# A change to a kernel

A Trainium2 kernel in raw Bass. Each change is traced through the code before it is run; then its result is given, and at the end why.

## The inputs

From the reference program:

~~~python
D_MODEL = 1024
BATCH = 1
SEQ = 512
DEPTH = 2
GLA_HEADS = 4
GLA_DK = 64
GLA_DV = 128
GLA_GATE_RANK = 16
GLA_TAU = 16.0
GLA_CHUNK = 64
MLSTM_HEADS = 4
MLSTM_DH = 128
MLSTM_CONV = 4
MLSTM_CHUNK = 64
SB_HEADS = 8
SB_DH = 64
SB_BLOCK = 128
DIL_PAIRS = ((128, 1), (512, 4), (2048, 16))
DIL_HEADS_PER_GROUP = 4
DIL_DH = 64
DIL_HEADS = len(DIL_PAIRS) * DIL_HEADS_PER_GROUP
N_REL_BUCKETS = 32
REL_MAX_DIST = 2048
D_FF = ((8 * D_MODEL + 3 * 256 - 1) // (3 * 256)) * 256
LN_EPS = 1e-5
RES_ALPHA = (2 * DEPTH) ** 0.25
OUT_BETA = (8 * DEPTH) ** -0.25
ADA_SCALE = 0.1
NEG_INF = -1e30
N_EVEN = (DEPTH + 1) // 2
N_ODD = DEPTH // 2
GLA_QK = GLA_HEADS * GLA_DK
GLA_V = GLA_HEADS * GLA_DV
ML_W = MLSTM_HEADS * MLSTM_DH
AB_SPLITS = (GLA_QK, GLA_QK, GLA_V, GLA_V, GLA_GATE_RANK, 2 * ML_W, ML_W, MLSTM_HEADS, MLSTM_HEADS, ML_W)
AB_IN = sum(AB_SPLITS)
AB_OUT = GLA_V + ML_W
SB_W = SB_HEADS * SB_DH
DIL_W = DIL_HEADS * DIL_DH
CD_IN = sum(CD_SPLITS)
def setup_inputs(seed: int = 0) -> dict:
    key = jax.random.key(seed)
    ks = jax.random.split(key, 22)
    nrm = lambda k, shape, s: jax.random.normal(k, shape, jnp.float32) * s
    d = D_MODEL
    return {
        'x': nrm(ks[0], (BATCH, SEQ, d), 1.0),
        'c': nrm(ks[1], (BATCH, d), 1.0),
        'ada_w': nrm(ks[2], (DEPTH, d, 6 * d), ADA_SCALE * d ** -0.5),
        'ada_b': nrm(ks[3], (DEPTH, 6 * d), 0.01),
        'ln_g': 1.0 + nrm(ks[4], (DEPTH, 2, d), 0.02),
        'ln_b': nrm(ks[5], (DEPTH, 2, d), 0.02),
        'ab_w_in': nrm(ks[6], (N_EVEN, d, AB_IN), d ** -0.5),
        'gla_wa_up': nrm(ks[7], (N_EVEN, GLA_GATE_RANK, GLA_QK), GLA_GATE_RANK ** -0.5),
        'gla_ba': nrm(ks[8], (N_EVEN, GLA_QK), 0.1),
        'gla_norm_g': 1.0 + nrm(ks[9], (N_EVEN, GLA_V), 0.02),
        'ml_conv_w': nrm(ks[10], (N_EVEN, MLSTM_CONV, 2 * ML_W), MLSTM_CONV ** -0.5),
        'ml_conv_b': nrm(ks[11], (N_EVEN, 2 * ML_W), 0.01),
        'ml_b_i': nrm(ks[12], (N_EVEN, MLSTM_HEADS), 0.1),
        'ml_b_f': jnp.linspace(3.0, 6.0, MLSTM_HEADS)[None, :] + nrm(ks[13], (N_EVEN, MLSTM_HEADS), 0.1),
        'ml_norm_g': 1.0 + nrm(ks[14], (N_EVEN, ML_W), 0.02),
        'ab_w_out': nrm(ks[15], (N_EVEN, AB_OUT, d), OUT_BETA * AB_OUT ** -0.5),
        'cd_w_in': nrm(ks[16], (N_ODD, d, CD_IN), d ** -0.5),
        'rel_bias': nrm(ks[17], (N_REL_BUCKETS, DIL_HEADS), 0.5),
        'cd_w_out': nrm(ks[18], (N_ODD, CD_OUT, d), OUT_BETA * CD_OUT ** -0.5),
        'ffn_w1': nrm(ks[19], (DEPTH, d, D_FF), d ** -0.5),
        'ffn_w3': nrm(ks[20], (DEPTH, d, D_FF), d ** -0.5),
        'ffn_w2': nrm(ks[21], (DEPTH, D_FF, d), OUT_BETA * D_FF ** -0.5),
    }
def setup_inputs(seed=0):
    import zlib
    import numpy as np
    out = dict(_drawn_inputs(seed))
    spreads = {}
    factors = {'ada_b': 4.543,
     'gla_wa_up': 3.403,
     'gla_ba': 8.0,
     'gla_norm_g': 141.75,
     'ml_conv_b': 8.0,
     'ml_b_i': 200.0,
     'ml_norm_g': 155.636,
     'rel_bias': 4.95}
    for name, (base, spread) in spreads.items():
        noise = np.random.default_rng([zlib.crc32(name.encode()), seed]).standard_normal(out[name].shape)
        drawn = base * np.exp(spread * noise) if base else spread * noise
        out[name] = jnp.asarray(drawn.astype(out[name].dtype))
    for name, factor in factors.items():
        out[name] = (out[name] * factor).astype(out[name].dtype)
    return out
~~~

## The kernel

This version passes the check below. Parts that the changes do not touch are left out, as marked.

~~~python
from contextlib import ExitStack
import numpy as np
import concourse.bass as bass
from concourse import mybir
ALU = mybir.AluOpType
ACT = mybir.ActivationFunctionType
F32 = mybir.dt.float32
F32R = mybir.dt.float32r
U32 = mybir.dt.uint32
P = 128
D = 1024
S = 512
KC = D // P
TB = S // P
# ... lines 15 to 18 left out
ALPHA = 4 ** 0.25
EPS = 1e-5
TAU = 16.0
NEG = -1e30
SLOT = 1024
RAW = 4
RING = 4
CONV_RING = 6
DIL = ((128, 1), (512, 4), (2048, 16))
RES = 4
# ... lines 29 to 32 left out
def stage_table():
    table, n = {}, 0
    def add(name, count):
        nonlocal n
        table[name] = (n, count)
# ... lines 38 to 48 left out
    for layer in (0, 1):
# ... lines 50 to 58 left out
                add(f"out1{p}", 2)
        add(f"ffn{layer}", 4 * (FC // 2))
        for p in range(4):
# ... lines 62 to 71 stand in the diff
            n += STAGES[name][1]
        elif name[-1] == "0":
            table[wide] = (n, OUT_K[wide])
            n += OUT_K[wide]
    return table, n
SLOTS, N_USED = slot_table()
# ... lines 78 to 95 left out
C_N = 642
M_RESET, M_SEL, M_SAME, M_CAUSAL, M_WAUP = 0, 512, 1024, 1152, 1280
M_N = 1536
# ... lines 99 to 114 left out
V_C = 0
V_ADAB = V_C + KC
V_LNG = V_ADAB + 96
V_LNB = V_LNG + 32
V_BA = V_LNB + 32
# ... lines 120 to 124 left out
V_N = V_BF + 1
# ... lines 126 to 128 left out
def build_program(nc, wstream, astream, xT, vecs, const, const0, wa_up, dsel, rel, ln_rows, out):
    ctx = ExitStack()
    sems = {}
    def sem(name):
        if name not in sems:
            sems[name] = ctx.enter_context(nc.semaphore(name))
        return sems[name]
    place = [16512]
    def at(name, shape, dt=F32, offset=None):
        size = int(np.prod(shape[1:])) * 4
        size = (size + 31) // 32 * 32
        if offset is None:
            offset = place[0]
            place[0] += size
        return nc.alloc_sbuf_tensor_at(name, shape, dt, offset=offset)
    xa = at("xa", [P, KC, TB, P])
    x_in = xa[:].rearrange("q n t c -> q n (t c)")
    hi_at = place[0]
    h_hi = at("h_hi", [P, KC, S], F32R)
    h_lo = at("h_lo", [P, KC, S], F32R)
    raw = at("raw", [P, RAW, SLOT])
    w_hi = at("w_hi", [P, RING, SLOT], F32R)
    w_lo = at("w_lo", [P, RING, SLOT], F32R)
    ada_raw_at = place[0]
    ada_raw = at("ada_raw", [P, 2, SLOT])
    ada_acc = at("ada_acc", [P, SLOT])
    tmp = at("tmp", [P, 2, S])
    cst = at("cst", [P, C_N])
    vec = at("vec", [P, V_N])
    c_act = at("c_act", [P, KC])
    mod = at("mod", [P, 12, KC])
    scl = at("scl", [P, 4, KC])
    bia = at("bia", [P, 4, KC])
# ... lines 162 to 165 left out
    stats2 = at("stats2", [P, 16, 6])
    mv2 = at("mv2", [P, 16, 2])
    cols = at("cols", [P, 6, 16])
# ... lines 169 to 174 stand in the diff
        assert arena + (col + int(np.prod(shape[1:]))) * 4 <= 229344, (name, arena)
        return at(name, shape, dt, offset=arena + 4 * col)
    hid_hi = ar("hid_hi", [P, FC, S], 0, F32R)
    hid_lo = ar("hid_lo", [P, FC, S], FC * S, F32R)
    gate_mixer = ar("gate_mixer", [P, D], 8192)
# ... lines 180 to 186 stand in the diff
    vb = ar("vb", [P, TB, 4, 129], 6144)
    qk = ar("qk", [P, KC, S], 8208)
    q_in = ar("q_in", [P, 2, S], 12304)
# ... lines 190 to 195 left out
    t1, t2, t3, scan_b = (ar(n, [P, 2, S], 1024 * i) for i, n in enumerate(("gate_t1", "gate_t2", "gate_t3", "scan_b")))
    a_low = ar("a_low", [16, S], 18960)
# ... lines 198 to 202 left out
    mcon = ar("mcon", [P, M_N], 23008 - M_N)
# ... lines 204 to 224 left out
    ps = ctx.enter_context(nc.psum_tensor("ps", [P, 8, S], F32))
# ... lines 226 to 229 left out
    H_BASE = {"in": 0, "cat0": 8, "norm0": 16, "norm1": 32, "cat1": 48, "norm2": 54, "norm3": 0}
    full_count = [0]
    out_free = []
    uses = []
    where = {}
    def use(name, free, last_slot=None, own=1):
        i = len(uses)
        full = []
        for b in range(2):
            if b < own or last_slot is None:
                full_count[0] += 1
                full.append(("bank_full", full_count[0]))
            else:
                full.append(("slot_done", last_slot + 1))
# ... lines 244 to 252 stand in the diff
        use(name + "+", free1, last(name))
    def vgroup(name):
# ... lines 255 to 261 stand in the diff
    vgroup("vb")
    group("ra", [("ra_ready", 2)], [("ra_ready", 4)])
# ... lines 264 to 286 left out
    def pair(name):
        return 2 * uses[where[name]][0]
    def wait_full(eng, name, b):
        s, v = uses[where[name]][1][b]
        eng.wait_ge(sem(s), v)
    def wait_pair(eng, name):
        i = where[name]
        if i >= 2:
            for s, v in uses[i - 2][2]:
                eng.wait_ge(sem(s), v)
# ... lines 297 to 299 left out
    def tile_of(n, width=P):
        return slice(n * width, (n + 1) * width)
    eps_col = vec_eps[:]
# ... lines 303 to 306 left out
    AV_BANK = (7, 7, 7, 3)
# ... lines 308 to 310 left out
    v_dst = {
# ... lines 312 to 317 left out
    def v_src(name, tb):
        part, b = (name, tb) if tb < 2 else (name + "+", tb - 2)
        bank = ps[:, pair(part) + b, :]
        if name == "vb":
            return bank.rearrange("q (h d) -> q h d", h=4)
        if name[:2] == "vd":
            return (bank[:, 0:256] if name == "vd1" else bank).rearrange("q (a b d) -> q a b d", b=2, d=64)
        return bank
# ... lines 326 to 330 left out
        h, part = score_step(s)
# ... lines 332 to 358 left out
        return ps[:, 4 * hf + n // 2, 256 * (n % 2):256 * (n % 2) + 256]
    def gate_row(i):
# ... lines 361 to 366 stand in the diff
            return wstream[STAGES[name][0] + i]
        panel_size = len(panel_slots(OUT_K[name])) * P * SLOT
        start = (STAGES[name + "0"][0] + i // 4) * P * SLOT + i % 4 * 256
        return bass.AP(wstream.tensor, start, [[SLOT, P], [panel_size, 4], [1, 256]])
# ... lines 371 to 394 stand in the diff
            source = slot_source(s)
            dst = raw[:, s % RAW, :]
            if len(source.shape) == 3:
                dst = dst.rearrange("q (a x) -> q a x", a=4)
            sp.dma_start(dst, source).then_inc(sem(f"raw_landed{s % RAW}"), 16)
# ... lines 400 to 403 left out
        def gate_in(i):
            sp.wait_ge(sem(f"gate_stored{i}"), 16)
            sp.dma_start(gate_row(i).rearrange("q a b c -> q a (b c)"), bass.AP(row_dram.tensor, (6 + i) * D, [[0, P], [256, 4], [1, 256]])).then_inc(sem("gate_landed"), 16)
        def ln_in(i):
            sp.wait_ge(sem("ln_stored"), 32)
            sp.dma_start(ln_rows2[:], bass.AP(row_dram.tensor, i * D, [[0, P], [3 * D, 2], [1, D]])).then_inc(sem("ln_landed"), 16)
        def load_ada(i):
# ... lines 411 to 422 stand in the diff
                                 allow_slow_non_contiguous=True).then_inc(sem("ln_stored"), 16)
                gate_out(0)
        sp.wait_ge(sem("ml_s_full"), 4)
        sp.wait_ge(sem("num_full"), 4)
        gate_in(0)
        ln_in(0)
        for s in range(s0, s0 + 4):
            load(s)
        with sp.Fori(1, FC // 2) as j:
            for u in range(4):
                sp.wait_ge(sem("w_lo_ready"), 4 * j + (s0 + u - RAW + 1))
                sp.dma_start(raw[:, (s0 + u) % RAW, :], wstream[bass.ds(4 * j + (s0 + u + store_of("ffn0")), 1)].rearrange("s p n -> p (s n)")
                             ).then_inc(sem(f"raw_landed{(s0 + u) % RAW}"), 16)
                sp.wait_ge(sem("ada_step"), 4 * j + (36 + u - 1))
# ... lines 437 to 447 left out
                sp.wait_ge(sem("slot_done"), d0)
# ... lines 449 to 452 left out
        sp.wait_ge(sem("slot_done"), d0 + FC)
# ... lines 454 to 468 left out
                sp.wait_ge(sem("w_lo_ready"), 4 * j + (s1 + u - RAW + 1))
# ... lines 470 to 477 left out
                sp.wait_ge(sem("slot_done"), d1)
                gate_in(3)
                sp.dma_start(rows_gb[:], ln_rows).then_inc(sem("in_rows"), 16)
        for tb in range(TB):
# ... lines 482 to 485 left out
    def _(pool):
# ... lines 487 to 489 left out
                                    ALU.subtract).then_inc(sem("w_lo_ready"), 1)
# ... lines 491 to 497 left out
    def _(act):
# ... lines 499 to 502 left out
                act.wait_ge(sem("slot_done"), s - RING + 1)
            nc.scalar.activation(w_hi[:, slot, :], raw[:, slot, :], ACT.Copy).then_inc(sem("w_hi_ready"), 1)
        def hi_until(n):
            for s in range(done[0], min(n, N_USED)):
                to_hi(s, s % RING, s >= RING)
            done[0] = max(done[0], min(n, N_USED))
        def ahead(name):
            hi_until(SLOTS[name][0] + SLOTS[name][1] + RING - 1)
        def hi_of_chunk(e, n):
            act.wait_ge(sem("h_tmp_ready"), e + 1)
            nc.scalar.activation(h_hi[:, n, :], tmp[:, e % 2, :], ACT.Copy).then_inc(sem("h_hi_ready"), 1)
        def warm_sqrt():
# ... lines 515 to 525 stand in the diff
        def v_blocks(name, dst):
            for tb in (0, 2):
# ... lines 528 to 533 stand in the diff
        nc.scalar.preload_act_table_set("natural_log_exp_and_others")
        act.wait_ge(sem("row_step"), 2)
# ... lines 536 to 543 stand in the diff
            nc.scalar.activation(t1[:, p, :], t1[:, p, :], ACT.Exp).then_inc(step, 1)
        for p in range(2):
            act.wait_ge(step, p + 1)
            nc.scalar.activation(t1[:, p, :], t1[:, p, :], ACT.Ln, bias=1.0).then_inc(step, 1)
        for p in range(2):
            act.wait_ge(prep, 2 * p + 6)
            nc.scalar.activation(t1[:, p, :], scan_b[:, p, :], ACT.Exp, scale=1 / TAU).then_inc(step, 1)
            nc.scalar.activation(dec[:, p, :], scan_b[:, p, CHUNK - 1::CHUNK], ACT.Exp, scale=1 / TAU)
            nc.scalar.activation(t3[:, p, :], scan_b[:, p, :], ACT.Exp, scale=-1 / TAU).then_inc(step, 1)
# ... lines 553 to 562 stand in the diff
            for b in range(2):
                ch = 2 * p + b
                wait_full(act, name, b)
                if ch >= CONV_RING:
                    act.wait_ge(sem("conv_done"), ch - CONV_RING + 1)
# ... lines 568 to 582 stand in the diff
            for i in range(4):
                hi_until(SLOTS[name][0] + i + RING)
                x_chunk((0 if name == "ra" else 4) + i)
            ahead(name)
            for tb in range(TB):
                part, b = (name, tb) if tb < 2 else (name + "+", tb - 2)
                wait_full(act, part, b)
                nc.scalar.activation(og[:, tb, col:col + S], ps[:, pair(part) + b, :], func).then_inc(sem(f"{name}_ready"), 1)
# ... lines 591 to 593 left out
        def ml_weights(h):
# ... lines 595 to 599 left out
            for j in range(TB):
                bias = a_col[:, j * 4 + h:j * 4 + h + 1]
# ... lines 602 to 628 left out
            act.wait_ge(sem("h_tmp_ready"), e + 1)
# ... lines 630 to 656 left out
        def ffn(layer):
            s0 = SLOTS[f"ffn{layer}"][0]
            f0 = uses[where[f"gate{layer}_0"]][1][0][1]
            gate = pair(f"gate{layer}_0")
            def step(j, first=False):
# ... lines 662 to 664 left out
                    act.wait_ge(*((sem("bank_full"), 2 * j + f0) if b == 0 else (sem("slot_done"), 4 * j + (s0 + 2))))
                    if first:
                        act.wait_ge(sem("h_ready"), H_BASE[f"norm{2 * layer}"] + 2 * KC)
# ... lines 668 to 683 left out
        def qk_panel(part):
# ... lines 685 to 687 left out
            src = ps[:, pair(part), :]
# ... lines 689 to 694 left out
        for part in ("qc0", "qc1", "kc0", "kc1"):
# ... lines 696 to 718 left out
        for i, part in enumerate(FILL):
# ... lines 720 to 726 left out
                act.wait_ge(sem("ada_step"), 12 * KC)
# ... lines 728 to 740 left out
        def dil_exp(h, kind):
            act.wait_ge(sem("nm_ready"), 1)
            for t in range(TB):
                i = nc.scalar.activation(lgs[kind][:, h, t, :], lgs[kind][:, h, t, :], ACT.Exp,
                                         bias=nm[:, kind, TB * t + h:TB * t + h + 1])
# ... lines 746 to 762 left out
    def _(pe):
        def slot_waits(s):
            pe.wait_ge(sem("w_hi_ready"), s + 1)
            pe.wait_ge(sem("w_lo_ready"), s + 1)
        def mm3(o, w_h, w_l, x_h, x_l, start, stop):
            pe.matmul(o, w_h, x_l, start=start, stop=False)
            pe.matmul(o, w_h, x_h, start=False, stop=False)
            return pe.matmul(o, w_l, x_h, start=False, stop=stop)
        def wpart(w, s, kk, b):
            return w[:, s % RING, kk * 256 + b * P:kk * 256 + (b + 1) * P]
        def turn(i, hf):
            if i == 0 and hf == 0:
                pe.wait_ge(sem("mod_ready"), 5)
# ... lines 776 to 783 left out
        def out_rows(i, name, nk, x_h, x_l, ready, first_wait=None):
# ... lines 785 to 804 left out
                m.then_inc(sem("slot_done"), 1)
# ... lines 806 to 812 left out
                        m.then_inc(sem("slot_done"), 1)
# ... lines 814 to 820 left out
        def halves(i, jobs):
            for hf in range(2):
                part = half_of(hf)
                for q, (name, first) in enumerate(jobs):
                    if hf == 0:
                        wait_pair(pe, name)
                    for u in range(2):
# ... lines 828 to 830 left out
                        for b in range(2):
                            for kk in range(4):
                                k = 4 * u + kk
                                if q == 0 and b == 0:
                                    pe.wait_ge(sem("h_ready"), H_BASE[f"norm{i}"] + KC * hf + k + 1)
                                m = mm3(ps[:, pair(name) + b, part], wpart(w_hi, s, kk, b), wpart(w_lo, s, kk, b),
                                        h_hi[:, k, part], h_lo[:, k, part], k == 0, k == KC - 1)
                                if hf and b == 0 and k == KC - 1:
                                    m.then_inc(sem("bank_full"), 1)
                        if hf:
# ... lines 841 to 853 stand in the diff
                        if ready and b == 0:
                            pe.wait_ge(sem(ready[0]), ready[1] + k + 1)
                        m = mm3(ps[:, bank + b, :], wpart(w_hi, s, kk, b), wpart(w_lo, s, kk, b), x_h[:, k, :], x_l[:, k, :],
                                k == 0, k == nk - 1)
                        if b == 0 and k == nk - 1:
                            m.then_inc(sem("bank_full"), 1)
                m.then_inc(sem("slot_done"), 1)
        def group(name, kk_n, width, beside=None):
            first, count = SLOTS[name]
            wait_pair(pe, name)
            for i in range(count):
                s = first + i
                slot_waits(s)
                for tb in range(TB):
                    part, b = (name, tb) if tb < 2 else (name + "+", tb - 2)
                    if i == 0 and tb == 2:
                        wait_pair(pe, part)
                    o = ps[:, pair(part) + b, 0:width]
                    tokens = slice(tb, S, RES) if name == "vd0" else tile_of(tb)
                    for kk in range(kk_n):
                        k = i * kk_n + kk
                        w = slice(kk * width, (kk + 1) * width)
                        start, stop = k == 0, k == KC - 1
                        pe.matmul(o, h_lo[:, k, tokens], w_hi[:, s % RING, w], start=start, stop=False)
                        pe.matmul(o, h_hi[:, k, tokens], w_hi[:, s % RING, w], start=False, stop=False)
                        m = pe.matmul(o, h_hi[:, k, tokens], w_lo[:, s % RING, w], start=False, stop=stop)
                    if i == count - 1 and tb < TB - 1:
                        m.then_inc(sem("bank_full"), 1)
                m.then_inc(sem("slot_done"), 1)
                if beside is not None:
                    turn_x(beside + i)
        def ada_cols(blk, bank=7):
            pe.wait_ge(sem("ada_step"), KC * (blk + 1) if isinstance(blk, int) else KC * blk + KC)
            for n in range(KC):
                m = pe.matmul(ps[:, bank, n:n + 1], ada_acc[:, tile_of(n)], one_col, start=True, stop=True)
# ... lines 889 to 921 stand in the diff
                m = pe.transpose(ps[:, 6, 16 * k + 4 * tb:16 * k + 4 * tb + 4], rows[:, r, tile_of(tb)], ident[0:4, 0:4])
        m.then_inc(sem("am_full"), 1)
        panel("qkb0", KC, h_hi, h_lo)
        for p in range(2):
            pe.wait_ge(sem("prep_dve"), 2 * p + 14)
# ... lines 927 to 930 left out
        for h in range(4):
            p, e = divmod(h, 2)
            if h == 0:
# ... lines 934 to 941 stand in the diff
            m.then_inc(sem("gla_s_full"), 1)
        panel("qkb2", KC, h_hi, h_lo)
        def chunk_sums(p):
            for c in range(NCH - 1):
                if c == 0:
                    pe.wait_ge(*((sem("gla_p_ready"), 4) if p == 0 else (sem("st_ready"), 7)))
                if c == 0:
                    pe.wait_ge(sem("v_dve"), 2)
# ... lines 950 to 953 left out
                    m.then_inc(sem("kv_full"), 1)
        chunk_sums(0)
# ... lines 956 to 961 stand in the diff
            if tb == 3:
                pe.wait_ge(sem("o_done"), 1)
# ... lines 964 to 988 left out
                pe.wait_ge(sem("qk_ready"), KC)
# ... lines 990 to 998 left out
                pe.wait_ge(sem("v_dve"), 4)
# ... lines 1000 to 1025 left out
                pe.wait_ge(sem("h_tmp_ready"), e - 1)
# ... lines 1027 to 1034 left out
        pe.wait_ge(sem("mod_ready"), 4)
        out_rows(0, "out0", KC, h_hi, h_lo, ("h_ready", H_BASE["cat0"]), ("h_tmp_ready", H_BASE["cat0"] + KC))
        def ffn(layer):
            s0 = SLOTS[f"ffn{layer}"][0]
            i = where[f"gate{layer}_0"]
            def step(j):
# ... lines 1041 to 1053 left out
                                    m.then_inc(sem("bank_full"), 1)
                        m.then_inc(sem("slot_done"), 1)
# ... lines 1056 to 1062 left out
                pe.wait_ge(sem("mod_ready"), 10)
# ... lines 1064 to 1077 left out
        pe.wait_ge(sem("mod_ready"), 11)
# ... lines 1079 to 1108 left out
                pe.wait_ge(sem("mod_ready"), 12)
# ... lines 1110 to 1112 left out
                pe.wait_ge(sem("h_tmp_ready"), H_BASE["cat1"] + 2)
# ... lines 1114 to 1118 left out
        for i, part in enumerate(FILL):
# ... lines 1120 to 1157 left out
        for kind in range(2):
            for t in range(TB):
                src = m_rows[:, t:S:RES] if kind == 0 else m_rows[:, tile_of(t)]
# ... lines 1161 to 1183 left out
        pe.wait_ge(sem("h_tmp_ready"), H_BASE["cat1"] + 4)
# ... lines 1185 to 1191 left out
        pe.wait_ge(sem("h_tmp_ready"), H_BASE["cat1"] + 6)
# ... lines 1193 to 1195 left out
    def _(dve):
        chain = [0]
        V = nc.vector
        def link(ins):
            chain[0] += 1
            ins.then_inc(sem("dve_chain"), 1)
            dve.wait_ge(sem("dve_chain"), chain[0])
        def vcol(c, n=1):
            return vec[:, c:c + n]
        def lo_of_chunk(e, n):
            dve.wait_ge(sem("h_hi_ready"), e + 1)
            V.tensor_tensor(h_lo[:, n, :], tmp[:, e % 2, :], h_hi[:, n, :].bitcast(F32), ALU.subtract).then_inc(sem("h_ready"), 1)
        def tmp_free(e):
            if e >= 2:
                dve.wait_ge(sem("h_ready"), e - 1)
        def ada_slot(i, src, first):
            k = i % KC
            if first:
                if i:
                    dve.wait_ge(sem("ada_step"), i)
                V.tensor_scalar(ada_acc[:], src, c_act[:, k:k + 1], None, ALU.mult).then_inc(sem("ada_step"), 1)
            else:
                dve.wait_ge(sem("ada_step"), i)
                V.scalar_tensor_tensor(ada_acc[:], src, c_act[:, k:k + 1], ada_acc[:], ALU.mult, ALU.add
                                       ).then_inc(sem("ada_step"), 1)
        def mod_block(blk, bank=7):
            dve.wait_ge(sem("ada_cols"), blk + 1)
            V.tensor_tensor(mod[:, blk, :], ps[:, bank, 0:KC], vcol(V_ADAB + blk * KC, KC), ALU.add).then_inc(sem("mod_ready"), 1)
        def ada_block(blk, before=True, ks=range(KC)):
            if blk > 2 and before:
                mod_block(blk - 1)
            for k in ks:
                i = KC * blk + k
                dve.wait_ge(sem(f"ada_landed{i % 2}"), 16 * ((i - 16) // 2 + 1))
                ada_slot(i, ada_raw[:, i % 2, :], k == 0)
        def gate_col(i):
            dve.wait_ge(sem("mod_ready"), (3, 6, 9, 12)[i])
            V.tensor_scalar(gate1[:, i, :], mod[:, (2, 5, 8, 11)[i], :], 1.0, None, ALU.add).then_inc(sem("gate_ready"), 1)
        def derive(i, blk_shift, blk_scale, ln):
            if ln is None:
                V.tensor_scalar(scl[:, i, :], mod[:, blk_scale, :], 1.0, None, ALU.add)
                link(V.tensor_copy(bia[:, i, :], mod[:, blk_shift, :]))
                return
# ... lines 1239 to 1271 stand in the diff
        V.tensor_tensor(rows[:, 1, :], rows[:, 2, :], rows[:, 1, :], ALU.subtract).then_inc(sem("row_step"), 1)
        V.tensor_scalar(rows[:, 0, :], ips, vec[32:36, V_BI:V_BI + 1], None, ALU.add).then_inc(sem("row_step"), 1)
        prep = sem("prep_dve")
        dve.wait_ge(sem("row_act"), 2)
        link(V.tensor_tensor(rows[:, 2, :], rows[:, 2, :], rows[:, 1, :], ALU.subtract))
        link(V.tensor_tensor_scan(rows[:, 1, :], rows[:, 2, :], rows[:, 2, :], 0.0, ALU.add, ALU.min))
        link(V.tensor_tensor(rows[:, 0, :], rows[:, 0, :], rows[:, 1, :], ALU.subtract))
# ... lines 1279 to 1295 stand in the diff
        for p in range(2):
            dve.wait_ge(sem("prep_act"), p + 3)
            V.tensor_tensor(t2[:, p, :], t2[:, p, :], t1[:, p, :], ALU.subtract).then_inc(prep, 1)
            dve.wait_ge(prep, 2 * p + 5)
            V.tensor_tensor_scan(scan_b[:, p, :], mcon[:, M_RESET:M_RESET + S], t2[:, p, :], 0.0, ALU.mult, ALU.add).then_inc(prep, 1)
        for p in range(2):
            dve.wait_ge(prep, 2 * p + 6)
            b3 = scan_b[:, p, :].rearrange("q (c t) -> q c t", t=CHUNK)
            V.tensor_tensor(t2[:, p, :].rearrange("q (c t) -> q c t", t=CHUNK),
# ... lines 1305 to 1320 stand in the diff
        V.tensor_copy(a_col, ps[:, 6, 0:16]).then_inc(sem("am_copied"), 1)
        def conv(p):
            for b in range(2):
                ch = 2 * p + b
                dve.wait_ge(sem("conv_in"), ch + 1)
                if ch >= 2:
                    dve.wait_ge(sem("qk_ready"), ch - 1)
# ... lines 1328 to 1334 left out
                V.scalar_tensor_tensor(y, q_raw[:, ch % CONV_RING, 0:S], tap(0), y, ALU.mult, ALU.add).then_inc(sem("conv_done"), 1)
# ... lines 1336 to 1343 left out
        def states(p):
            for c in range(NCH - 1):
                dve.wait_ge(sem("kv_full"), 2 * p + (1 if c < 4 else 2))
                if c:
                    dve.wait_ge(sem("st_ready"), 7 * p + c)
                for e in range(2):
# ... lines 1350 to 1352 left out
                        i = V.tensor_copy(st[r, p, 0, :], kv)
                    else:
                        i = V.scalar_tensor_tensor(st[r, p, c, :], st[r, p, c - 1, :], dec[r, p, c:c + 1], kv, ALU.mult, ALU.add)
# ... lines 1356 to 1367 stand in the diff
                dve.wait_ge(sem("ra_ready"), TB)
            for h in range(4):
# ... lines 1370 to 1390 left out
                dve.wait_ge(sem("qk_ready"), KC)
# ... lines 1392 to 1446 left out
            V.tensor_scalar(tmp[:, e % 2, :], ps[:, 4 + n % 2, :], vcol(V_GN + n), None, ALU.mult).then_inc(sem("h_tmp_ready"), 1)
# ... lines 1448 to 1453 left out
            dve.wait_ge(sem("h_ready"), max(H_BASE[f"norm{i}"], e - 3))
# ... lines 1455 to 1457 left out
                            ).then_inc(sem("h_tmp_ready"), 1)
# ... lines 1459 to 1462 left out
                            ).then_inc(sem("h_ready"), 1)
# ... lines 1464 to 1471 left out
            dve.wait_ge(sem("mod_ready"), (5, 8, 11)[i])
# ... lines 1473 to 1524 left out
                    dve.wait_ge(*((sem("bank_full"), 2 * j + f0) if b == 0 else (sem("slot_done"), 4 * j + (s0 + 4))))
# ... lines 1526 to 1541 left out
                            dve.wait_ge(sem("ada_step"), 8 * it + (40 + k))
                            V.scalar_tensor_tensor(ada_acc[:], ada_raw[:, k % 2, :], c_act[:, k:k + 1], ada_acc[:], ALU.mult,
                                                   ALU.add).then_inc(sem("ada_step"), 1)
                        else:
                            V.tensor_scalar(ada_acc[:], ada_raw[:, 0, :], c_act[:, 0:1], None, ALU.mult
                                            ).then_inc(sem("ada_step"), 1)
                    step(2 * it + (u + 1))
                dve.wait_ge(sem("ada_cols"), it + 6)
                V.tensor_tensor(mod[:, bass.ds(it + 5, 1), :].rearrange("p o t -> p (o t)"), ps[:, 7, 0:KC],
                                vec[:, bass.ds(KC * it + (V_ADAB + 5 * KC), KC)], ALU.add).then_inc(sem("mod_ready"), 1)
# ... lines 1552 to 1601 left out
            V.tensor_copy(tmp[:, e % 2, :], src).then_inc(sem("h_tmp_ready"), 1)
            lo_of_chunk(e, n)
        softplus(0)
        for i, part in enumerate(FILL):
# ... lines 1606 to 1655 left out
                            ).then_inc(sem("h_tmp_ready" if h % 2 else "dil_out"), 1)
# ... lines 1657 to 1675 left out
    def panel(name, a, nk):
        first = STAGES[name][0]
        for i, (k0, n) in enumerate(panel_slots(nk)):
            s[first + i, :, :n * 256] = tiles(a[k0 * P:(k0 + n) * P], n, 256)
    def group(name, a, kk, width):
        first, count = STAGES[name]
        for i in range(count):
            s[first + i] = tiles(a[i * kk * P:(i + 1) * kk * P], kk, width)
    ab, cd = w["ab_w_in"][0], w["cd_w_in"][0]
    narrow = np.zeros((D, P), np.float32)
# ... lines 1686 to 1697 left out
    for layer, wo, nk in ((0, w["ab_w_out"][0], KC), (1, w["cd_w_out"][0], 6)):
# ... lines 1699 to 1737 left out
    const, const0 = constants()
# ... lines 1739 to 1759 left out
~~~

## The check

Each version is built for the chip and then run in the instruction-level simulator with its race detector on. The run must end, and the outputs must be finite and agree with the reference within bounds. A version can fail by a data race, a semaphore race, a deadlock, NaN or inf, wrong values, a read of memory that it has not written, or a refusal by the build. The simulator fills memory that was never written with NaN and refuses most reads of bytes that still belong to an earlier tile. The race detector takes semaphore waits and drains, with what follows from them, as order. Queue order serves between TensorE's matmuls and transposes, except in the row-tile case below; on another engine it does not order a compute instruction's write after an earlier compute instruction's read, whatever the distance. It also counts as data races, when nothing orders them, two engines on one PSUM bank and 32-partition quadrant, reads included; two matmuls from different row tiles of one tiling mode into one bank and quadrant; and two Pool instructions in which different Q7 cores both read or both write the same 16 partitions, the cores being counted from each operand's start partition. A wait on an engine's compute instruction covers its earlier compute instructions. Most reads of SBUF or PSUM bytes last written under another tensor's name are refused, padding included.

## Change 1, to the kernel above

~~~diff
--- before.py
+++ after.py
@@ -62,10 +62,13 @@
             add(f"down{layer}{p}", len(panel_slots(FC)))
     return table, n
 STAGES, N_SLOTS = stage_table()
+FIRST = (("va", 0), ("qa", 0), ("va", 1), ("va", 2), ("qa", 1), ("va", 3))
 OUT_K = {"out0": KC, "down0": FC, "out1": 6, "down1": FC}
 def slot_table():
-    table, n = {}, 0
+    table, n = {}, len(FIRST)
     for name in STAGES:
+        if name in ("va", "qa"):
+            continue
         wide = name[:-1]
         if wide not in OUT_K:
             table[name] = (n, STAGES[name][1])
@@ -169,6 +172,7 @@
     vec_eps = at("vec_eps", [P, 1])
     nmr = at("nmr", [P, TB])
     warm = at("warm", [P, 1])
+    ones = at("ones", [P, 1])
     arena = place[0]
     assert arena + 22528 * 4 <= 229344, arena
     def ar(name, shape, col, dt=F32):
@@ -180,7 +184,7 @@
     ln_rows2 = ar("ln_rows2", [P, 2, D], 9216)
     gate_ffn = at("gate_ffn", [P, KC, S], offset=hi_at)
     row_dram = nc.dram_tensor("row_scratch", (10, D), F32, kind="Internal").ap()
-    ada_first = ar("ada_first", [P, 16, SLOT], 0)
+    ada_first = ar("ada_first", [P, 4, KC, 2, 256], 0)
     rows_gb = at("rows_gb", [P, 2, D], offset=hi_at + KC * S * 4)
     og = ar("og", [P, TB, D], 0)
     va = ar("va", [P, TB, S], 4096)
@@ -244,9 +248,10 @@
         uses.append((i % 2, full, free))
         where[name] = i
     def last(name):
+        if name == "va":
+            return len(FIRST) - 1
         first, n = SLOTS[name]
         return first + n - 1
-    use("narrow", [("low_ready", 1), ("row_step", 3)], 0)
     V_FREE = {"va": 0, "vb": 1, "vc": 2, "vd0": 3, "vd1": 4}
     def group(name, free0, free1):
         use(name, free0, last(name), own=2)
@@ -255,7 +260,7 @@
         i = V_FREE[name]
         group(name, [("v_act", 2 * i + 1), ("v_dve", 2 * i + 1)], [("v_act", 2 * i + 2), ("v_dve", 2 * i + 2)])
     vgroup("va")
-    use("qa", [("prep_dve", 12)], last("qa"))
+    use("narrow", [("low_ready", 1), ("row_step", 3)], last("narrow"))
     use("ka", [("prep_dve", 16)], last("ka"))
     for p in range(4):
         use(f"qkb{p}", [("conv_in", 2 * p + 2)], last(f"qkb{p}"))
@@ -361,6 +366,9 @@
         g = gate_mixer[:].rearrange("q (a x) -> q a x", a=4) if i % 2 == 0 else gate_ffn[:, 0:4, 256:512]
         return g.rearrange("q a (b c) -> q a b c", c=P)
     def slot_source(s):
+        if s < len(FIRST):
+            name, i = FIRST[s]
+            return wstream[STAGES[name][0] + i]
         name = next(n for n in SLOTS if SLOTS[n][0] <= s < SLOTS[n][0] + SLOTS[n][1])
         i = s - SLOTS[name][0]
         if name not in OUT_K:
@@ -371,24 +379,22 @@
     def store_of(name):
         return STAGES[name][0] - SLOTS[name][0]
     block = ctx.enter_context(nc.Block())
-    ADA_AFTER = {5: 2, 23: 3, 35: 4}
+    ADA_BESIDE = {14: (16,), 15: (17,), 18: (18,), 19: (19,), 20: (20, 21), 21: (22,), 22: (23,), 23: (24,), 24: (25,),
+                  26: (26, 27), 27: (28, 29), 28: (30, 31), 35: range(32, 40)}
     ROWS_AFTER = 14
     @block.sync
     def _(sp):
         sp.dma_start(vec[:], vecs).then_inc(sem("in_vec"), 16)
-        for q in range(4):
-            sp.dma_start(ada_first[:, 4 * q:4 * q + 4, :],
-                         astream[4 * q:4 * q + 4].rearrange("s p n -> p s n")).then_inc(sem(f"in_ada{q}"), 16)
-            if q == 1:
-                sp.dma_start(cst[:], const).then_inc(sem("in_const"), 16)
-            if q == 3:
-                sp.dma_start(x_in[:, 0:4, :], xT[0:4 * P].rearrange("(k p) t -> p k t", p=P)).then_inc(sem("in_x0"), 16)
-        sp.dma_start(raw[:, 0, :], wstream[0]).then_inc(sem("raw_landed0"), 16)
-        sp.dma_start(x_in[:, 4:8, :], xT[4 * P:].rearrange("(k p) t -> p k t", p=P)).then_inc(sem("in_x1"), 16)
-        for s in range(1, RAW):
-            sp.dma_start(raw[:, s, :], wstream[s]).then_inc(sem(f"raw_landed{s}"), 16)
-        sp.dma_start(mcon[:, 0:M_WAUP], const0).then_inc(sem("in_mcon"), 16)
-        sp.dma_start(mcon[0:16, M_WAUP:M_N], wa_up).then_inc(sem("in_mcon"), 16)
+        def load_pair(p, k0, n):
+            for k in range(k0, k0 + n, 4):
+                kn = min(4, n)
+                for blk in range(2):
+                    sp.dma_start(ada_first[:, p, k:k + kn, blk, :],
+                                 bass.AP(astream.tensor, (blk * KC + k) * P * SLOT + p * 256, [[SLOT, P], [P * SLOT, kn], [1, 256]])
+                                 ).then_inc(sem(f"in_ada{p}_{k}"), 16)
+        def load_x(p):
+            sp.dma_start(x_in[:, 2 * p:2 * p + 2, :], xT[2 * p * P:2 * (p + 1) * P].rearrange("(k p) t -> p k t", p=P)
+                         ).then_inc(sem(f"in_x{p}"), 16)
         def load(s):
             if s >= RAW:
                 sp.wait_ge(sem("w_lo_ready"), s - RAW + 1)
@@ -411,12 +417,25 @@
             if i >= 18:
                 sp.wait_ge(sem("ada_step"), i - 1)
             sp.dma_start(ada_raw[:, i % 2, :], astream[i]).then_inc(sem(f"ada_landed{i % 2}"), 16)
+        for k in range(0, KC, 2):
+            load_pair(0, k, 2)
+        load_x(0)
+        load(0)
+        load(1)
+        for p in range(1, 4):
+            load_pair(p, 0, KC)
+            load_x(p)
+            load(p + 1)
+            if p > 1:
+                load(2 * p)
+        sp.dma_start(cst[:], const).then_inc(sem("in_const"), 16)
+        sp.dma_start(mcon[:, 0:M_WAUP], const0).then_inc(sem("in_mcon"), 16)
+        sp.dma_start(mcon[0:16, M_WAUP:M_N], wa_up).then_inc(sem("in_mcon"), 16)
         s0 = SLOTS["ffn0"][0]
-        for s in range(RAW, s0):
+        for s in range(len(FIRST), s0):
             load(s)
-            if s in ADA_AFTER:
-                for k in range(KC):
-                    load_ada(KC * ADA_AFTER[s] + k)
+            for i in ADA_BESIDE.get(s, ()):
+                load_ada(i)
             if s == ROWS_AFTER:
                 for col, row in ((V_LNG, 0), (V_LNB, 3)):
                     sp.dma_start(bass.AP(row_dram.tensor, row * D, [[1, P], [P, 3 * KC]]), vec[:, col:col + 3 * KC],
@@ -515,11 +534,21 @@
             nc.scalar.activation(warm[:], eps_col, ACT.Sqrt)
         act.wait_ge(sem("in_vec"), 16)
         nc.scalar.activation(c_act[:], vec[:, V_C:V_C + KC], ACT.Silu).then_inc(sem("c_ready"), 1)
-        for n in range(KC):
-            hi_of_chunk(H_BASE["in"] + n, n)
-            if n % 2:
-                hi_until(n // 2 + 1)
-        hi_until(RING)
+        def x_scaled(n):
+            if n % 2 == 0:
+                act.wait_ge(sem("first_mod"), n // 2 + 1)
+                act.wait_ge(sem(f"in_x{n // 2}"), 16)
+            if n >= 2:
+                act.wait_ge(sem("h_ready"), n - 1)
+            nc.scalar.activation(tmp[:, n % 2, :], x_in[:, n, :], ACT.Identity, scale=scl[:, 0, n:n + 1], bias=mod[:, 0, n:n + 1]
+                                 ).then_inc(sem("h_tmp_ready"), 1)
+        for p in range(4):
+            for n in (2 * p, 2 * p + 1):
+                x_scaled(n)
+                hi_of_chunk(H_BASE["in"] + n, n)
+                if p == 0:
+                    hi_until(n + 1)
+            hi_until((3, 5, 6, 8)[p])
         def x_chunk(n):
             act.wait_ge(sem("x_turned"), n + 1)
             nc.scalar.activation(xa[:, n, :, :].rearrange("q t c -> q (t c)"), ps[:, 7, :], ACT.Copy).then_inc(sem("xa_ready"), 1)
@@ -528,6 +557,7 @@
                 part = name if tb == 0 else name + "+"
                 wait_full(act, part, 0)
                 nc.scalar.activation(dst(tb), v_src(name, tb), ACT.Copy).then_inc(sem("v_act"), 1)
+        v_blocks("va", v_dst["va"])
         ahead("narrow")
         wait_full(act, "narrow", 0)
         nc.scalar.activation(a_low[:], ps[0:16, pair("narrow"), :], ACT.Copy).then_inc(sem("low_ready"), 1)
@@ -536,8 +566,7 @@
         nc.scalar.activation(rows[:, 1, :], rows[:, 1, :], ACT.Exp).then_inc(sem("row_act"), 1)
         act.wait_ge(sem("row_act"), 1)
         nc.scalar.activation(rows[:, 1, :], rows[:, 1, :], ACT.Ln, bias=1.0).then_inc(sem("row_act"), 1)
-        ahead("va")
-        v_blocks("va", v_dst["va"])
+        hi_until(SLOTS["ka"][0] + RING)
         step, prep = sem("prep_act"), sem("prep_dve")
         for p in range(2):
             act.wait_ge(prep, 2 * p + 2)
@@ -553,10 +582,13 @@
         for p in range(2):
             act.wait_ge(prep, p + 9)
             nc.scalar.activation(t2[:, p, :], t2[:, p, :], ACT.Exp, scale=1 / TAU).then_inc(step, 1)
-        ahead("qa")
         ahead("ka")
         act.wait_ge(sem("am_copied"), 1)
         nc.scalar.activation(em_col, ps[:, 6, 16:32], ACT.Exp, scale=-1.0).then_inc(sem("em_ready"), 1)
+        def conv_silu(p):
+            for ch in (2 * p, 2 * p + 1):
+                act.wait_ge(sem("conv_done"), ch + 1)
+                nc.scalar.activation(qk[:, ch, :], tmp[:, ch % 2, :], ACT.Silu).then_inc(sem("qk_ready"), 1)
         for p in range(4):
             name = f"qkb{p}"
             ahead(name)
@@ -568,15 +600,15 @@
                 else:
                     act.wait_ge(sem("pads_ready"), 1)
                 nc.scalar.activation(q_raw[:, ch % CONV_RING, 3:3 + S], ps[:, pair(name) + b, :], ACT.Copy).then_inc(sem("conv_in"), 1)
-            for b in range(2):
-                ch = 2 * p + b
-                act.wait_ge(sem("conv_done"), ch + 1)
-                nc.scalar.activation(qk[:, ch, :], tmp[:, b, :], ACT.Silu).then_inc(sem("qk_ready"), 1)
             if p == 0:
                 for k in range(2):
                     act.wait_ge(sem("kd_full"), k + 1)
                     nc.scalar.activation(kdt[:, :, k, :], ps[:, 4 + k, :].rearrange("q (t d) -> q t d", t=TB), ACT.Copy
                                          ).then_inc(sem("kd_ready"), 1)
+            else:
+                conv_silu(p - 1)
+        hi_until(SLOTS["vb"][0] + RING)
+        conv_silu(3)
         ahead("vb")
         v_blocks("vb", v_dst["vb"])
         for name, func, col in (("ra", ACT.Silu, 0), ("ob", ACT.Sigmoid, S)):
@@ -841,13 +873,15 @@
                             m.then_inc(sem("slot_done"), 1)
                     if hf == 0 and q == 0:
                         turn(i, 1)
-        def panel(name, nk, x_h, x_l, ready=None):
+        def panel(name, nk, x_h, x_l, ready=None, between=None):
             wait_pair(pe, name)
             first = SLOTS[name][0]
             bank = pair(name)
             for i, (k0, n) in enumerate(panel_slots(nk)):
                 s = first + i
                 slot_waits(s)
+                if i == 1 and between:
+                    between()
                 for b in range(2):
                     for kk in range(n):
                         k = k0 + kk
@@ -889,33 +923,69 @@
             m.then_inc(sem("ada_cols"), 1)
         def turn_x(n):
             if n == 0:
-                pe.wait_ge(sem("st_ready"), 14)
+                pe.wait_ge(sem("mod_ready"), 3)
             else:
                 pe.wait_ge(sem("xa_ready"), n)
             for tb in range(TB):
                 m = pe.transpose(ps[:, 7, tile_of(tb)], x_in[:, n, tile_of(tb)], ident)
             m.then_inc(sem("x_turned"), 1)
+        def first_cols(p):
+            pe.wait_ge(sem("first_step"), KC * (p + 1))
+            for blk in range(2):
+                for c in range(2):
+                    a = 512 * (p % 2) + 256 * blk + P * c
+                    m = pe.matmul(ps[:, 6 + p % 2, 2 * blk + c:2 * blk + c + 1], ada_acc[:, a:a + P], ones[:], start=True, stop=True)
+            m.then_inc(sem("first_cols"), 1)
+        def first_va(k):
+            s = (0, 2, 3, 5)[k // 2]
+            w = slice(k % 2 * S, (k % 2 + 1) * S)
+            for tb in range(TB):
+                o = ps[:, tb, :]
+                tokens = tile_of(tb)
+                pe.matmul(o, h_lo[:, k, tokens], w_hi[:, s % RING, w], start=k == 0, stop=False)
+                pe.matmul(o, h_hi[:, k, tokens], w_hi[:, s % RING, w], start=False, stop=False)
+                m = pe.matmul(o, h_hi[:, k, tokens], w_lo[:, s % RING, w], start=False, stop=k == KC - 1)
+                if k == KC - 1 and tb < TB - 1:
+                    m.then_inc(sem("bank_full"), 1)
+            if k % 2:
+                m.then_inc(sem("slot_done"), 1)
+        def first_qa(k):
+            s = (1, 4)[k // 4]
+            for b in range(2):
+                m = mm3(ps[:, 4 + b, :], wpart(w_hi, s, k % 4, b), wpart(w_lo, s, k % 4, b), h_hi[:, k, :], h_lo[:, k, :],
+                        k == 0, k == KC - 1)
+            if k % 4 == 3:
+                m.then_inc(sem("slot_done"), 1)
+        assert pair("va") == 0 and pair("va+") == 2
+        for p in range(4):
+            first_cols(p)
+            for k in (2 * p, 2 * p + 1):
+                pe.wait_ge(sem("h_ready"), H_BASE["in"] + k + 1)
+                for part in (first_qa, first_va) if k % 4 == 3 else (first_va, first_qa):
+                    if k in (0, 2, 4, 6):
+                        slot_waits((0, 2, 3, 5)[p])
+                    if k in (0, 4):
+                        slot_waits((1, 4)[p // 2])
+                    part(k)
+        pe.sem_inc(sem("ada_cols"), 2)
+        wait_pair(pe, "narrow")
+        s = SLOTS["narrow"][0]
+        slot_waits(s)
+        for k in range(KC):
+            m = mm3(ps[0:96, pair("narrow"), :], w_hi[:, s % RING, k * P:k * P + 96], w_lo[:, s % RING, k * P:k * P + 96],
+                    h_hi[:, k, :], h_lo[:, k, :], k == 0, k == KC - 1)
+        m.then_inc(sem("bank_full"), 1)
+        pe.wait_ge(sem("bank_full"), uses[where["narrow"]][1][0][1])
+        pe.sem_inc(sem("slot_done"), 1)
+        def gate_rows():
+            pe.wait_ge(sem("in_mcon"), 32)
+            pe.wait_ge(sem("low_ready"), 1)
+            for p in range(2):
+                m = pe.matmul(ps[:, 6 + p, :], mcon[0:16, M_WAUP + p * P:M_WAUP + (p + 1) * P], a_low[:], start=True, stop=True)
+            m.then_inc(sem("gate_full"), 1)
+        panel("ka", KC, h_hi, h_lo, between=gate_rows)
         pe.wait_ge(sem("in_const"), 16)
-        ada_cols(0)
-        pe.wait_ge(sem("mod_ready"), 1)
-        ada_cols(1)
-        slot_waits(0)
-        for k in range(KC):
-            pe.wait_ge(sem("h_ready"), H_BASE["in"] + k + 1)
-            m = mm3(ps[0:96, 0, :], w_hi[:, 0, k * P:k * P + 96], w_lo[:, 0, k * P:k * P + 96], h_hi[:, k, :], h_lo[:, k, :],
-                    k == 0, k == KC - 1)
-        m.then_inc(sem("bank_full"), 1)
-        pe.wait_ge(sem("bank_full"), 1)
-        pe.sem_inc(sem("slot_done"), 1)
-        group("va", 2, S)
-        pe.wait_ge(sem("in_mcon"), 32)
-        pe.wait_ge(sem("low_ready"), 1)
-        for p in range(2):
-            m = pe.matmul(ps[:, 4 + p, :], mcon[0:16, M_WAUP + p * P:M_WAUP + (p + 1) * P], a_low[:], start=True, stop=True)
-        m.then_inc(sem("gate_full"), 1)
-        ada_cols(2)
-        panel("qa", KC, h_hi, h_lo)
-        panel("ka", KC, h_hi, h_lo)
+        pe.wait_ge(sem("prep_dve"), 4)
         pe.wait_ge(sem("row_step"), 4)
         for k, r in ((0, 0), (1, 2)):
             for tb in range(TB):
@@ -934,8 +1004,6 @@
                 pe.wait_ge(sem("kd_ready"), 2)
             if h == 2:
                 pe.wait_ge(sem("em_ready"), 1)
-            if h == 3:
-                pe.wait_ge(sem("mod_ready"), 3)
             for tb in range(TB):
                 m = pe.matmul(ps[:, GLA_BANK[h], tile_of(tb)], k_in[64 * e:64 * e + 64, p, tile_of(tb)],
                               q_in[64 * e:64 * e + 64, p, tile_of(tb)], start=True, stop=True)
@@ -956,6 +1024,8 @@
         panel("qkb3", KC, h_hi, h_lo)
         chunk_sums(1)
         group("vb", 2, S)
+        pe.wait_ge(sem("st_ready"), 14)
+        ada_cols(2)
         group("ra", 2, S, beside=0)
         pe.wait_ge(sem("st_ready"), 14)
         for tb in range(TB):
@@ -1239,33 +1309,43 @@
             V.scalar_tensor_tensor(scl[:, i, :], mod[:, blk_scale, :], 1.0, vcol(V_LNG + ln * KC, KC), ALU.add, ALU.mult)
             link(V.scalar_tensor_tensor(bia[:, i, :], mod[:, blk_scale, :], 1.0, vcol(V_LNB + ln * KC, KC), ALU.add, ALU.mult))
             link(V.tensor_tensor(bia[:, i, :], bia[:, i, :], mod[:, blk_shift, :], ALU.add))
+        V.memset(ones[:], 1.0)
+        V.memset(eps_col, EPS).then_inc(sem("ada_step"), 2 * KC)
         dve.wait_ge(sem("c_ready"), 1)
-        for blk in range(2):
-            if blk:
-                mod_block(0)
+        def first_block(p):
+            acc = ada_acc[:, 512 * (p % 2):512 * (p % 2) + 512].rearrange("q (b x) -> q b x", b=2)
+            if p >= 2:
+                dve.wait_ge(sem("first_cols"), p - 1)
             for k in range(KC):
-                i = KC * blk + k
-                dve.wait_ge(sem(f"in_ada{i // 4}"), 16)
-                ada_slot(i, ada_first[:, i, :], k == 0)
-        mod_block(1)
-        dve.wait_ge(sem("mod_ready"), 2)
-        derive(0, 0, 1, None)
-        link(V.memset(eps_col, EPS))
-        dve.wait_ge(sem("in_x0"), 16)
-        def chunk_from(e, n, src, i):
-            tmp_free(e)
-            V.tensor_scalar(tmp[:, e % 2, :], src, scl[:, i, n:n + 1], bia[:, i, n:n + 1], ALU.mult, ALU.add
-                            ).then_inc(sem("h_tmp_ready"), 1)
-        for n in range(KC):
-            if n == 4:
-                dve.wait_ge(sem("in_x1"), 16)
-            chunk_from(n, n, x_in[:, n, :], 0)
-            if n >= 1:
-                lo_of_chunk(n - 1, n - 1)
-        lo_of_chunk(KC - 1, KC - 1)
-        V.memset(vb[:, :, :, 128:129], 1.0)
+                step = KC * p + k
+                if p == 0 and k % 2 == 0 or k % 4 == 0:
+                    dve.wait_ge(sem(f"in_ada{p}_{k}"), 32)
+                if k == 0:
+                    ins = V.tensor_scalar(acc, ada_first[:, p, k, :, :], c_act[:, k:k + 1], None, ALU.mult)
+                else:
+                    dve.wait_ge(sem("first_step"), step)
+                    ins = V.scalar_tensor_tensor(acc, ada_first[:, p, k, :, :], c_act[:, k:k + 1], acc, ALU.mult, ALU.add)
+                ins.then_inc(sem("first_step"), 1)
+        def first_mod(p):
+            n = slice(2 * p, 2 * p + 2)
+            dve.wait_ge(sem("first_cols"), p + 1)
+            link(V.tensor_tensor(mod[:, 0:2, n], ps[:, 6 + p % 2, 0:4].rearrange("q (b c) -> q b c", b=2),
+                                 vec[:, V_ADAB:V_ADAB + 2 * KC].rearrange("q (b c) -> q b c", b=2)[:, :, n], ALU.add))
+            V.tensor_scalar(scl[:, 0, n], mod[:, 1, n], 1.0, None, ALU.add).then_inc(sem("first_mod"), 1)
+        for p in range(4):
+            first_block(p)
+            first_mod(p)
+            for n in (2 * p, 2 * p + 1):
+                lo_of_chunk(H_BASE["in"] + n, n)
+        V.memset(vb[:, :, :, 128:129], 1.0).then_inc(sem("mod_ready"), 2)
+        def v_blocks(name):
+            for tb in (1, 3):
+                part = name if tb == 1 else name + "+"
+                wait_full(dve, part, 1)
+                V.tensor_copy(v_dst[name](tb), v_src(name, tb)).then_inc(sem("v_dve"), 1)
+        v_blocks("va")
         wait_full(dve, "narrow", 0)
-        fps, ips = ps[64:68, 0, :], ps[32:36, 0, :]
+        fps, ips = ps[64:68, pair("narrow"), :], ps[32:36, pair("narrow"), :]
         V.tensor_scalar(rows[:, 1, :], fps, vec[64:68, V_BF:V_BF + 1], 0.0, ALU.add, ALU.max)
         V.tensor_scalar(rows[:, 2, :], fps, vec[64:68, V_BF:V_BF + 1], 0.0, ALU.add, ALU.min).then_inc(sem("row_step"), 1)
         dve.wait_ge(sem("row_step"), 1)
@@ -1279,17 +1359,10 @@
         link(V.tensor_tensor_scan(rows[:, 3, :], rows[:, 0, :], rows[:, 0, :], 0.0, ALU.max, ALU.max))
         V.tensor_scalar(neg_g[:], rows[:, 3, :], -1.0, None, ALU.mult)
         V.tensor_tensor(rows[:, 2, :], rows[:, 1, :], rows[:, 3, :], ALU.add).then_inc(sem("row_step"), 1)
-        def v_blocks(name):
-            for tb in (1, 3):
-                part = name if tb == 1 else name + "+"
-                wait_full(dve, part, 1)
-                V.tensor_copy(v_dst[name](tb), v_src(name, tb)).then_inc(sem("v_dve"), 1)
-        ada_block(2)
-        v_blocks("va")
         dve.wait_ge(sem("gate_full"), 1)
         for p in range(2):
-            V.tensor_scalar(t1[:, p, :], ps[:, 4 + p, :], vcol(V_BA + p), 0.0, ALU.add, ALU.max)
-            V.tensor_scalar(t2[:, p, :], ps[:, 4 + p, :], vcol(V_BA + p), 0.0, ALU.add, ALU.min).then_inc(prep, 1)
+            V.tensor_scalar(t1[:, p, :], ps[:, 6 + p, :], vcol(V_BA + p), 0.0, ALU.add, ALU.max)
+            V.tensor_scalar(t2[:, p, :], ps[:, 6 + p, :], vcol(V_BA + p), 0.0, ALU.add, ALU.min).then_inc(prep, 1)
             dve.wait_ge(prep, 2 * p + 1)
             V.tensor_tensor(t1[:, p, :], t2[:, p, :], t1[:, p, :], ALU.subtract).then_inc(prep, 1)
         dve.wait_ge(sem("in_mcon"), 32)
@@ -1305,16 +1378,13 @@
                             b3[:, :, CHUNK - 1:CHUNK].to_broadcast([P, NCH, CHUNK]), b3, ALU.subtract).then_inc(prep, 1)
         for p in range(2):
             dve.wait_ge(sem("prep_act"), 2 * p + 5)
-            wait_full(dve, "qa", p)
-            V.scalar_tensor_tensor(q_in[:, p, :], ps[:, pair("qa") + p, :], 0.125, t1[:, p, :], ALU.mult, ALU.mult).then_inc(prep, 1)
+            V.scalar_tensor_tensor(q_in[:, p, :], ps[:, 4 + p, :], 0.125, t1[:, p, :], ALU.mult, ALU.mult).then_inc(prep, 1)
         for p in range(2):
             dve.wait_ge(sem("prep_act"), 2 * p + 6)
             wait_full(dve, "ka", p)
             V.tensor_tensor(k_in[:, p, :], ps[:, pair("ka") + p, :], t3[:, p, :], ALU.mult).then_inc(prep, 1)
             dve.wait_ge(sem("prep_act"), p + 9)
             V.tensor_tensor(tmp[:, p, :], ps[:, pair("ka") + p, :], t2[:, p, :], ALU.mult).then_inc(prep, 1)
-        mod_block(2)
-        gate_col(0)
         dve.wait_ge(prep, 16)
         V.memset(q_raw[:, :, 0:3], 0.0).then_inc(sem("pads_ready"), 1)
         dve.wait_ge(sem("am_full"), 1)
@@ -1356,12 +1426,17 @@
                 i.then_inc(sem("st_ready"), 1)
         dve.wait_ge(sem("am_full"), 1)
         conv(1)
+        ada_block(2, False, range(0, 2))
         states(0)
         conv(2)
+        ada_block(2, False, range(2, 4))
         states(1)
         conv(3)
+        ada_block(2, False, range(4, KC))
+        v_blocks("vb")
+        mod_block(2)
+        gate_col(0)
         ada_block(3, False)
-        v_blocks("vb")
         for tb in range(TB):
             dve.wait_ge(sem("o_full"), tb + 1)
             if tb == 0:
~~~

### Trace

1. The hunks in order.
   - `slot_table`: `FIRST` puts va and qa in slots 0-5; the other stages start at 6.
   - SBUF: new `ones`; `ada_first` becomes [P, 4, KC, 2, 256].
   - `uses`: narrow comes third, and qa is dropped.
   - `slot_source`: slots below 6 are read from `FIRST`.
   - SP: `ADA_BESIDE`, `load_pair`, `load_x` and a new opening order touch `raw`, `raw_landed0..3`, `in_ada{p}_{k}` and `in_x{p}`.
   - ACT: `x_scaled`, an explicit `hi_until` schedule, and `conv_silu` one panel later.
   - PE: `first_cols` in banks 6/7, `first_va` in banks 0-3, `first_qa` in banks 4/5, narrow afterwards, gate rows in banks 6/7.
   - DVE: `first_block`, `first_mod`, and `ada_block(2)` split among the convolutions.

2. Slots. `FIRST` gives slot 0 va0, 1 qa0, 2 va1, 3 va2, 4 qa1, 5 va3. PE uses va slots (0, 2, 3, 5) and qa slots (1, 4), which agrees. `slot_done` is raised at k=1 (slot 0), k=3 (qa first, slot 1, then slot 2), k=5 (slot 3), and k=7 (slot 4, then 5), so the count rises in slot order. `last("va")` returns 5, and va+ bank 1 waits `slot_done` 6, the final increment. This closes.

3. `bank_full`. va holds 1 and 2 (own=2), va+ holds 3, narrow holds 4. `first_va` increments at k=7 for tb 0, 1, 2, giving 1, 2, 3, and the narrow product gives 4. The counts match.

4. Size of `ada_first`. 4·8·2·256 = 16384 columns, the same as 16·1024. Each `load_pair` chunk raises its semaphore by 16 twice (blk 0, 1), and DVE waits 32. For p=0, n=2 gives k = 0, 2, 4, 6. For p≥1, n=8 gives k = 0, 4 with kn=4. DVE's `p == 0 and k % 2 == 0 or k % 4 == 0` waits at those same places.

5. SP opening, by hand. `load(0)` and `load(1)` come first. The loop then runs `load(p + 1)` and, `if p > 1`, `load(2 * p)`.
   - p=1: `load(2)`.
   - p=2: `load(3)`, `load(4)`.
   - p=3: `load(4)`, `load(6)`.

   Afterwards `for s in range(len(FIRST), s0)` begins with `load(6)`. The sequence is 0, 1, 2, 3, 4, 4, 6, 6, 7, 8, 9. Slot 4 and slot 6 are loaded twice and slot 5 never. Does `load` skip a repeat? Its body is `if s >= RAW: sp.wait_ge(sem("w_lo_ready"), s - RAW + 1)`, then `source = slot_source(s)`, `dst = raw[:, s % RAW, :]` and the `dma_start`. These lines are contiguous and contain no guard.

6. First consequence: the two `load(4)` calls. Both write `raw[:, 0, :]`. Each waits only `w_lo_ready` 1, which frees the buffer from slot 0. Between them on the SP queue stand `load_pair(3, 0, KC)` and `load_x(3)`, which are DMAs without a wait on `raw_landed0`. The second call's wait is already met. Could queue order serve? The Trainium skill's DMA page says two DMAs through one engine or queue are not ordered in their writes, and that only the completion semaphore orders them. Nothing therefore orders the two writes of the same 4 KiB per partition. The second write is also unordered with ACT's read in `to_hi(4, ...)`: the second DMA waits for nothing later than slot 0. This is a data race on `raw` on every schedule.

7. Second consequence: the semaphore. `raw_landed0` gets 16 from slot 0 and then two groups of 16 from the two copies of slot 4. The exact consumer wait in `to_hi` stands on a left-out line; with one load per slot it would be 32 for slot 4. Increments of both copies can then fill that count. This is a real semaphore hazard, but it follows from the same doubled DMA, and its increments come after the data writes.

8. Third consequence: slot 5. Its raw buffer is 5 % 4 = 1, and `raw_landed1` has only 16 from `load(1)`. The next DMA on that buffer is `load(9)`, which waits `w_lo_ready` 6, which is slot 5's own low half. With a wait for its landing (left-out line), `to_hi(5)` cannot start, and SP stalls at `load(9)`. PE at k=6 then waits `h_ready` 7, ahead of `slot_waits(5)`. A hang follows if the run gets that far. Without such a wait, slot 5 would convert slot 1's bytes instead.

9. Repeated `load(6)`. Both write `raw[:, 2, :]` after `w_lo_ready` 3, with the `cst` and `mcon` DMAs between them and no wait. The unordered write pair occurs again, later.

10. Does the run reach the second `load(4)` before any stall? Its wait `w_lo_ready` 1 needs slot 0 converted. ACT does `hi_until(1)` after chunk 0, which needs `first_mod` 1, raised by DVE, and `in_x0` and pair 0, both issued by SP beforehand. `c_act` needs only `in_vec`. PE's `first_cols(0)` needs `first_step` 8, and `ones` was set by DVE earlier in the same queue as those steps. Slot 0 is converted, so SP proceeds and both copies are issued.

11. Remaining places, briefly.
    - `first_cols` banks alternate 6 and 7. For p=2 the matmuls rewrite bank 6 after `first_step` 24; those DVE steps follow `first_mod(0)`, whose read is chained by `link`.
    - `ada_acc` halves alternate too, and `dve.wait_ge(sem("first_cols"), p - 1)` protects the reuse.
    - `x_scaled` waits `h_ready` n-1 before rewriting `tmp[:, n % 2, :]`, which covers the last reader, `lo_of_chunk(n - 2)`.
    - Its bias reads `mod[:, 0, n]`, which `link` completes before `first_mod` is raised.
    - Gate rows in banks 6/7 wait `low_ready`, which comes after ACT's narrow read and hence after the projections.
    - qa in banks 4/5 is read by DVE before `prep_dve` 12; the transposes into those banks wait 14.
    - The pair parity of the later groups up to ob flips. `GLA_BANK` and other fixed banks are on left-out lines, so nothing is settled there.

12. Weighing. The doubled `load(4)` is certain on every schedule, and its second unordered write to `raw[:, 0, :]` occurs before slot 5 is wanted. The mixed counts of `raw_landed0` come after that write, and the missing slot 5 would only hang the run later. The forecast is a data race between two DMAs on `raw`, with the hang as the next fault in line.

Verdict before the run: it fails with a data race (chance of passing: 3 in 100).

### Result

The version failed with a data race.

~~~text
RaceCondition: Single-core race (core 0)
WRITE(raw_52) without proper synchronization with prior op WRITE(raw_52) that updates raw_landed0 to 32, but this WRITE only waited on raw_landed0 >= 16. Both are SDMA packets (numbered per (queue, engine) ring, over the whole run, in the order their producers registered them): prior is packets on HWDGE queue of SP (qSPDynamicHW) engines 0,1,2,3,4,5,6,7,8,9,10,11,12,13,14,15 (#24 on engine 0); current is packets on HWDGE queue of SP (qSPDynamicHW) engines 0,1,2,3,4,5,6,7,8,9,10,11,12,13,14,15 (#30 on engine 0): same ring (engine 0), but no packet from #24 up to (not including) #30 carries DMB  [cut]
Prior Instruction I-151 :  SP DMACopy wait:S[w_lo_ready]>=1 out=[dt.float32@raw_52_set:[[4096, 128], [1, 1024]]] in=[dt.float32@wstream_set+786432:[[1024, 128], [1, 1024]]] queue=qSPDynamicHW mode=Copy oob_is_err=True cce_op=AluOpType.bypass single_packet=False ant_dge_precooked=True  update:S[raw_landed0]+=16
Current Instruction I-158 :  SP DMACopy wait:S[w_lo_ready]>=1 out=[dt.float32@raw_52_set:[[4096, 128], [1, 1024]]] in=[dt.float32@wstream_set+786432:[[1024, 128], [1, 1024]]] queue=qSPDynamicHW mode=Copy oob_is_err=True cce_op=AluOpType.bypass single_packet=False ant_dge_precooked=True  update:S[raw_landed0]+=16
~~~

## Trying a fix

Steps 5 and 6 found it: I-151 and I-158 are the two `load(4)` calls, both waiting `w_lo_ready` 1 and writing `raw[:, 0, :]`. The message is cut. The repair must issue slots 0 to 5 once each, which also ends steps 8 and 9.

~~~diff
--- before.py
+++ after.py
@@ -426,7 +426,7 @@
             load_pair(p, 0, KC)
             load_x(p)
-            load(p + 1)
-            if p > 1:
-                load(2 * p)
+            load((2, 3, 5)[p - 1])
+            if p == 2:
+                load(4)
         sp.dma_start(cst[:], const).then_inc(sem("in_const"), 16)
         sp.dma_start(mcon[:, 0:M_WAUP], const0).then_inc(sem("in_mcon"), 16)
~~~

The opening now issues slots 0, 1, 2, 3, 4, 5 and the later loop continues at 6, so every landing count rises once per slot. `load(5)` waits `w_lo_ready` 2, which needs only slots 0 and 1, so no cycle appears. The risk is a fault that the race hid: the moved banks, the split `ada_block(2)` or the new waits in `ADA_BESIDE`, whose printed counts close but which meet left-out lines. Chance of passing: 82 in 100.

The patched version deadlocked.

~~~text
DeadlockException: Deadlock detected!
simulate(): machine quiescent with 6 timeline(s) still parked — deadlock:
  Core 0: ACT waits for SP, SP waits for DVE, DVE waits for ACT.
  The program has branches, so an instruction said to be still to come may never run.
  Core 0: ACT is stuck at I-784 (EventSemaphore, just before kernel.py:523): raw_landed3 (Sem115) is 48 and must be >= 64. SP I-186 (DMACopy, kernel.py:405) would add 16, but comes 1 instruction after I-184, where SP is stuck; 29 more instructions would add to it.
  Core 0: SP is stuck at I-184 (DMACopy, kernel.py:408): gate_ready (Sem124) is 0 and must be >= 1. DVE I-7209 (TensorScalarPtr, kernel.py:1303) would add 1, but comes 89 instructions after I-7071, where DVE is stuck; 3 more instructions would add to it.
[cut]
~~~

### A second try, on top of the first

The race is gone, and a deadlock that it hid now shows. The message, cut at its end, has SP at I-184 waiting `gate_ready` 1. That is likely inside `gate_out(0)`, called at `s == ROWS_AFTER`, 14. ACT wants `raw_landed3` 64, the fourth load of that buffer after slots 3, 7 and 11, so slot 15, behind I-184. `ahead("qkb1")` converts up to 15 before `conv_in` 3, and DVE's `conv(1)` waits that. The change moved `gate_col(0)` below `conv(3)` and `mod_block(2)`, but left `ROWS_AFTER = 14`. The row store has to follow all loads that `gate_col(0)` needs: vb slots up to 20 and ada slot 23, issued at 22. At 26, `load_ada(26)` already waits `ada_step` 25, reached only after `gate_col(0)`, so the store adds no wait.

~~~diff
--- before.py
+++ after.py
@@ -382,5 +382,5 @@
     ADA_BESIDE = {14: (16,), 15: (17,), 18: (18,), 19: (19,), 20: (20, 21), 21: (22,), 22: (23,), 23: (24,), 24: (25,),
                   26: (26, 27), 27: (28, 29), 28: (30, 31), 35: range(32, 40)}
-    ROWS_AFTER = 14
+    ROWS_AFTER = 26
     @block.sync
     def _(sp):
~~~

With the store at 26, slots 15 to 26 load without needing `gate_ready`, and DVE raises it before `ada_block(3, False)` begins. `gate_in(0)` and `ln_in(0)` stay behind the whole load loop, so the stored rows keep their order. The `ADA_BESIDE` waits at 18 to 28 ask for steps whose convolutions need only earlier slots. Left-out lines after the convolutions, with flipped bank pairs, remain the chief risk. Chance of passing: 80 in 100.

The patched version passed the check.

The pass confirms that loading each slot once removes the race and that `gate_out(0)` at 26 no longer closes the cycle; the patched version was not run on a chip. Placing SP's stop inside `gate_out(0)` guesses at a left-out body, as said. Both patches cure. The second also delays the two `ln_stored` row DMAs, which need no gate, past slot 26 and `load_ada(27)`; they could stay at 14 under their own condition.

## Why change 1 failed

The Trainium skill's DMA page gives the deciding rule: one queue does not order the writes of two DMAs, and only the completion semaphore does. Before the change, every slot was loaded once, and each load from slot 4 on waited for the low half of its buffer's previous slot.

The second fault follows another rule: a queue that stops at a wait issues nothing behind it, so the wait has to stand after every load that its producer needs. Before the change, `gate_col(0)` came ahead of the convolutions and `load(5)` was followed by all of ada block 2, so `ROWS_AFTER = 14` was safe. The change moved both and left that number.

A chip would be harmed too. The two `load(4)` carry identical bytes, but slot 5 is missing: `load(9)`, the next DMA on `raw[:, 1, :]`, waits `w_lo_ready` 6, which counts slot 5's own conversion. The run hangs if `to_hi(5)` waits for a landing (left-out line); otherwise slot 5 takes slot 1's bytes. Not run.

The trace in hindsight. Steps 5 and 6 decided the case, and both hold: the slot sequence recounts correctly, and the pair named is the one in the message. Steps 7 and 8 rest partly on the left-out landing wait of `to_hi`; the runs leave the mixed count on `raw_landed0` and the hang over slot 5 unsettled. The repeated `load(6)` of step 9 was never reached by a message. Step 11 passes over `gate_out(0)`, still at `ROWS_AFTER` 14 while `gate_col(0)` and most loads of ada block 2 moved behind it; the second run showed that omission as a deadlock. The patched version loads each slot once and stores the gate row after slot 26.

To carry over. When a change replaces a plain load loop with an interleaved schedule built from index expressions, write out the slot sequence, including the loop that follows, and check that every slot occurs exactly once; a repeated DMA into one ring buffer is not ordered by its queue. When the change also moves a producer later, check that each wait for it on the loading queue still stands behind every load that the producer needs.
